# A change to a kernel

A Trainium2 kernel in Tile. Each change is traced through the code before it is run; then its result is given, and at the end why.

## The inputs

From the reference program:

~~~python
D_MODEL = 2048
BATCH = 1
SEQ = 256
DEPTH = 1
N_BRANCH = 4
BRANCH_WIDTH = 512
EPS = 1e-6
N_MOD = 6
DA_HEADS = 4
DA_QK_DIM = 64
DA_V_DIM = 128
Q_BLOCK = 128
N_BUCKETS = 32
MAX_DISTANCE = 128
ML_HEADS = 4
ML_DIM = 128
ML_CONV = 4
GLA_HEADS = 4
GLA_DK = 64
GLA_DV = 128
GLA_RANK = 16
GLA_TAU = 16.0
CHUNK = 64
S5_CH = 16
S5_GROUPS = BRANCH_WIDTH // S5_CH
S5_STATE = 64
FFN_HIDDEN = -(-(8 * D_MODEL) // (3 * 256)) * 256
DA_QK_W = DA_HEADS * 2 * DA_QK_DIM
DA_V_W = DA_HEADS * DA_V_DIM
ML_W = ML_HEADS * ML_DIM
GLA_K_W = GLA_HEADS * GLA_DK
GLA_V_W = GLA_HEADS * GLA_DV
IN_SPLITS = (DA_QK_W, DA_QK_W, DA_V_W,
             ML_W, ML_W, ML_W, ML_W, ML_HEADS, ML_HEADS,
             GLA_K_W, GLA_K_W, GLA_V_W, GLA_V_W, GLA_RANK,
             BRANCH_WIDTH)
IN_WIDTH = sum(IN_SPLITS)
kernel_name = 'hybrid_gated_parallel_mixer_trunk'
~~~

The reference program's inputs, by name, type and shape:

~~~text
x: float32 [1, 256, 2048]
c: float32 [1, 2048]
ada_w: float32 [1, 2048, 12288]
ada_b: float32 [1, 12288]
norm_g: float32 [1, 4, 2048]
w_in: float32 [1, 2048, 5656]
rel_bias: float32 [32, 4]
diff_lambda: float32 [1, 4, 64]
ml_conv: float32 [1, 4, 1024]
ml_gate_b: float32 [1, 2, 4]
gla_wa2: float32 [1, 16, 256]
gla_ba: float32 [1, 256]
s5_a_re: float32 [1, 32, 64]
s5_a_im: float32 [1, 32, 64]
s5_log_dt: float32 [1, 32]
s5_b_re: float32 [1, 32, 64, 16]
s5_b_im: float32 [1, 32, 64, 16]
s5_c_re: float32 [1, 32, 16, 64]
s5_c_im: float32 [1, 32, 16, 64]
s5_d: float32 [1, 32, 16]
s5_glu_w: float32 [1, 512, 512]
s5_glu_b: float32 [1, 512]
w_branch: float32 [1, 4, 512, 2048]
w_gate: float32 [1, 4, 2048, 2048]
b_gate: float32 [1, 4, 2048]
w_out: float32 [1, 2048, 2048]
ffn_w_in: float32 [1, 2048, 11264]
ffn_w_out: float32 [1, 5632, 2048]
~~~

## The kernel

This version passes the check below.

~~~python
import math
from contextlib import ExitStack
import numpy as np
import concourse.bass as bass
import concourse.tile as tile
from concourse import mybir
from concourse._compat import with_exitstack
F32 = mybir.dt.float32
F32R = mybir.dt.float32r
I32 = mybir.dt.int32
AF = mybir.ActivationFunctionType
ALU = mybir.AluOpType
AX = mybir.AxisListType
PSUM = bass.MemoryType.PSUM
DRAM = bass.MemoryType.DRAM
P = 128
SEQ = 256
D = 2048
NK = D // P
HID = 5632
NJ = HID // P
EPS = 1e-6
LAM_INIT = 0.8 - 0.6 * math.exp(-0.3 * 0)
ROUNDS = (4, 4, 4, 4)
CH = 1024
NB = 4
NR = 3
NF4 = 15
NA = 4
HP = 300
SER = 3
AW = (0,1)*6
NPRE = 1
AR = (0.5, 0.5, 0.5, 0.5)
AB = 1
NATIVE = ()
S5R = (0.67, 0.67, 0.67, 0.67)
NLEAD = 4
GROUPS = ("gl_r", "gl_v", "da_q", "da_k", "da_v", "s5_u", "ml_q", "ml_k", "ml_v", "ml_o", "gl_qk")
TOKEN_MAJOR = ("da_v", "ml_v", "ml_o", "gl_v", "gl_r")
NEG = -1.0e30
MAGIC = 12582912.0
TWO_PI = 2.0 * math.pi
PI_LO = 3.1415925
VP = {}
_o = 0
for _n, _w in (("ada_b", 96), ("norm_g", 64), ("b_gate", 64), ("glu_b", 4), ("s5_d", 4), ("gla_ba", 2),
               ("conv", 32), ("a_re", 16), ("a_im", 16), ("log_dt", 16), ("ml_gb", 2)):
    VP[_n] = (_o, _o + _w)
    _o += _w
VPW = _o
@with_exitstack
def trunk(ctx: ExitStack, tc: tile.TileContext, A: dict, out: bass.AP, dbg=None):
    nc = tc.nc
    ve, se, te, sy = nc.vector, nc.scalar, nc.tensor, nc.sync
    def tt(o, a, b, op):
        return ve.tensor_tensor(out=o, in0=a, in1=b, op=op)
    def ts(o, a, s1, s2, op0, op1=None):
        if op1 is None:
            return ve.tensor_scalar(out=o, in0=a, scalar1=s1, scalar2=None, op0=op0)
        return ve.tensor_scalar(out=o, in0=a, scalar1=s1, scalar2=s2, op0=op0, op1=op1)
    def stt(o, a, s, b, op0, op1, accum=None):
        return ve.scalar_tensor_tensor(out=o, in0=a, scalar=s, in1=b, op0=op0, op1=op1, accum_out=accum)
    def act(o, i, f, bias=None, scale=None, accum=None):
        kw = {}
        if bias is not None:
            kw["bias"] = bias
        if scale is not None:
            kw["scale"] = scale
        if accum is not None:
            kw["accum_out"] = accum
        return se.activation(out=o, in_=i, func=f, **kw)
    def mm(o, l, r, start, stop):
        return te.matmul(o, lhsT=l, rhs=r, start=start, stop=stop, skip_group_check=True)
    def tap(name, ap):
        if dbg is not None and name in dbg:
            sy.dma_start(dbg[name], ap)
    MUL, ADD, SUB, MAX, MIN = ALU.mult, ALU.add, ALU.subtract, ALU.max, ALU.min
    cp = ctx.enter_context(tc.tile_pool(name="cp", bufs=1))
    ring = ctx.enter_context(tc.tile_pool(name="ring", bufs=1))
    hxp = ctx.enter_context(tc.tile_pool(name="hxp", bufs=NK))
    pmm = ctx.enter_context(tc.tile_pool(name="pmm", bufs=4, space=PSUM))
    pmx = ctx.enter_context(tc.tile_pool(name="pmx", bufs=2, space=PSUM))
    ps5 = ctx.enter_context(tc.tile_pool(name="ps5", bufs=1, space=PSUM))
    def mmtile():
        return pmm.tile([P, 512], F32, name="mmt", tag="mmt")
    def mxtile():
        return pmx.tile([P, 512], F32, name="mxt", tag="mxt")
    early = [None]
    def load(src, ada=False):
        if ada and early[0] is not None:
            raw = early[0].tile([P, 2048], F32, name="raw0", tag="raw0", bufs=NA)
        else:
            raw = ring.tile([P, 2048], F32, name="raw", tag="raw", bufs=NR)
        w = src.shape[-1]
        sy.dma_start(raw[:, :w], src)
        return raw[:, :w]
    def split(raw, pool=None, nb=NB):
        pool = pool or ring
        parts = []
        for h in range(0, raw.shape[-1], CH):
            s = raw[:, h : min(h + CH, raw.shape[-1])]
            n = s.shape[-1]
            hi = pool.tile([P, CH], F32R, name="whi", tag="whi", bufs=nb)
            lo = pool.tile([P, CH], F32R, name="wlo", tag="wlo", bufs=nb)
            se.copy(hi[:, :n], s)
            tt(lo[:, :n], s, hi[:, :n].bitcast(F32), SUB)
            parts.append((hi, lo))
        def get(off, width):
            hi, lo = parts[off // CH]
            o = off % CH
            return hi[:, o : o + width], lo[:, o : o + width]
        return get
    def weights(src, pool=None, nb=NB):
        return split(load(src), pool, nb)
    cb = cp.tile([P, D], F32, name="cb")
    vp = cp.tile([P, VPW], F32, name="vp")
    ones = cp.tile([P, P], F32, name="ones")
    ve.memset(ones, 1.0)
    epst = cp.tile([P, 1], F32, name="epst")
    ve.memset(epst, EPS)
    def V(name):
        a, b = VP[name]
        return vp[:, a:b]
    mixers = ExitStack()
    f4 = mixers.enter_context(tc.tile_pool(name="f4", bufs=NF4))
    first = ExitStack()
    fp = first.enter_context(tc.tile_pool(name="fp", bufs=1))
    early[0] = fp
    def f4t(name):
        return f4.tile([P, 4, 256], F32, name=name, tag="f4")
    for q in range(2):
        t = f4t("crow").rearrange("p a b -> p (a b)")
        sy.dma_start(t[0:1, :], A["c_row"][:, q * 1024 : q * 1024 + 1024])
        for b in range(2):
            ps = mmtile()
            mm(ps, ones[0:1, :], t[0:1, b * 512 : b * 512 + 512], True, True)
            c = q * 1024 + b * 512
            act(cb[:, c : c + 512], ps, AF.Silu)
    ada = cp.tile([P, 96], F32, name="ada")
    def ada_tile(v, j):
        raw = load(A["ada"][v, j], ada=True)
        col = ada[:, v * 16 + j : v * 16 + j + 1]
        stt(raw, raw, 1.0, cb, MUL, MUL, accum=col)
        if v > 1 and j == 15:
            tt(ada[:, v * 16 : v * 16 + 16], ada[:, v * 16 : v * 16 + 16], vp[:, v * 16 : v * 16 + 16], ADD)
    todo = [(v, j) for v in (2, 3, 4) for j in range(NK)]
    def take_ada(n):
        for _ in range(n):
            if todo:
                ada_tile(*todo.pop(0))
    for j in range(NPRE):
        ada_tile(0, j)
        ada_tile(1, j)
    sy.dma_start(vp, A["vp"])
    xq = []
    for q in range(4):
        t = f4t(f"xT{q}")
        sy.dma_start(t, A["xT"][:, 4 * q : 4 * q + 4, :])
        xq.append(t)
    pss = mxtile()
    for q in range(4):
        sq = f4t("sq")
        act(sq, xq[q], AF.Square)
        for k in range(4):
            mm(pss[:, :256], ones, sq[:, k, :], q == 0 and k == 0, q == 3 and k == 3)
    rb = fp.tile([P, 256], F32, name="rb")
    act(rb, pss[:, :256], AF.Sqrt, bias=epst, scale=1.0 / D)
    ve.reciprocal(out=rb, in_=rb)
    amul = cp.tile([P, 32], F32, name="amul")
    hx = []
    def chunks():
        for j in range(NK):
            for v in range(2):
                if j >= NPRE:
                    ada_tile(v, j)
                    yield
            x = xq[j // 4][:, j % 4, :]
            tt(ada[:, j : 32 : 16], ada[:, j : 32 : 16], vp[:, j : 32 : 16], ADD)
            t = hxp.tile([P, 512], F32R, name="hx", tag="hx")
            a = amul[:, j : j + 1]
            stt(a, ada[:, 16 + j : 17 + j], 1.0, vp[:, 96 + j : 97 + j], ADD, MUL)
            stt(x, x, a, rb, MUL, MUL)
            act(x, x, AF.Identity, bias=ada[:, j : j + 1])
            se.copy(t[:, 0:256], x)
            tt(t[:, 256:512], x, t[:, 0:256].bitcast(F32), SUB)
            hx.append(t)
            yield
    chunk_steps = chunks()
    def mm3(o, whl, xhl, start, stop):
        wh, wl = whl
        mm(o, wh, xhl[:, 0:256], start, False)
        mm(o, wh, xhl[:, 256:512], False, False)
        mm(o, wl, xhl[:, 0:256], False, stop)
    def mm3t(o, whl, xhl, tok, start, stop):
        wh, wl = whl
        xh = xhl[:, tok * P : tok * P + P]
        xl = xhl[:, 256 + tok * P : 256 + tok * P + P]
        mm(o, xh, wh, start, False)
        mm(o, xh, wl, False, False)
        mm(o, xl, wh, False, stop)
    proj = {}
    held = {"gl_r": [mxtile(), mxtile()],
            "gl_v": [ps5.tile([P, 512], F32, name="hs0", tag="ys"), ps5.tile([P, 512], F32, name="hs1", tag="bu")]}
    small = cp.tile([P, 256], F32, name="small")
    def group_mm(gname, banks, get, ks, f, l):
        for b in range(2):
            if gname in TOKEN_MAJOR:
                for i, (o, k) in enumerate(ks):
                    mm3t(banks[b], get(o * 512, 512), hx[k], b, f and i == 0, l and i == len(ks) - 1)
            else:
                for n in range(2):
                    for i, (o, k) in enumerate(ks):
                        mm3(banks[b][:, n * 256 : n * 256 + 256], get(o * 512 + (2 * b + n) * P, P),
                            hx[k], f and n == 0 and i == 0, l and i == len(ks) - 1)
    def group_out(gname, banks, first):
        if first:
            proj[gname] = f4t(gname)
        flat = proj[gname].rearrange("p a b -> p (a b)")
        for b in range(2):
            dst = flat[:, b * 512 : b * 512 + 512]
            if first:
                se.copy(dst, banks[b])
            else:
                tt(dst, banks[b], dst, ADD)
    def need(j):
        while len(hx) <= j:
            next(chunk_steps)
    k0 = 0
    for r, kr in enumerate(ROUNDS):
        last = r == len(ROUNDS) - 1
        ahead = 0 if last else 3 * ROUNDS[r + 1]
        rest = GROUPS
        if r == 0:
            lead, rest = GROUPS[:NLEAD], GROUPS[NLEAD:]
            lb = {g: held[g] if g in held else [mmtile(), mmtile()] for g in lead}
            for ka in range(0, kr, 2):
                kb = min(ka + 2, kr)
                need(kb - 1)
                for g, gname in enumerate(lead):
                    get = weights(A["w_in0"][g][:, ka * 512 : kb * 512])
                    group_mm(gname, lb[gname], get, [(k - ka, k) for k in range(ka, kb)], ka == 0, kb == kr)
            for gname in lead:
                if gname not in held:
                    group_out(gname, lb[gname], True)
        need(k0 + kr - 1)
        for i, gname in enumerate(rest):
            g = GROUPS.index(gname)
            gets = [weights(A[f"w_in{r}"][g][:, c : min(c + 2048, kr * 512)]) for c in range(0, kr * 512, 2048)]
            def get(off, width):
                return gets[off // 2048](off % 2048, width)
            keep = gname in held
            banks = held[gname] if keep else [mmtile(), mmtile()]
            group_mm(gname, banks, get, [(k, k0 + k) for k in range(kr)], r == 0 or not keep, True)
            if not keep or last:
                group_out(gname, banks, r == 0 or keep)
            if last:
                take_ada(AW[i])
            for _ in range(ahead * (i + 1) // len(rest) - ahead * i // len(rest)):
                next(chunk_steps)
        get = weights(A[f"w_sm{r}"])
        bank = mmtile()
        for k in range(kr):
            mm3(bank[:, :256], get(k * P, P), hx[k0 + k], k == 0, k == kr - 1)
        if r == 0:
            se.copy(small, bank[:, :256])
        else:
            tt(small, bank[:, :256], small, ADD)
        k0 += kr
    for n in GROUPS:
        tap(n, proj[n])
    tap("small", small)
    tap("ada", ada)
    first.close()
    early[0] = None
    mt = mixers.enter_context(tc.tile_pool(name="mt", bufs=2, reuse_waits="tile"))
    def A1(shape, name):
        return mt.tile(shape, F32, name=name, tag="A1", bufs=6)
    def A2(shape, name):
        return mt.tile(shape, F32, name=name, tag="A2", bufs=5)
    ident = cp.tile([P, P], F32, name="ident")
    sy.dma_start(ident, A["ident"])
    tri = mt.tile([P, P], F32, name="tri", tag="tri", bufs=1)
    sy.dma_start(tri, A["tri"])
    biasT = f4t("biasT")
    nlam = mt.tile([P, 1], F32, name="nlam", tag="nlam", bufs=1)
    dpool = mixers.enter_context(tc.tile_pool(name="dpool", bufs=1, space=DRAM))
    otag = {}
    def otile(i, h):
        t = mt.tile([P, 256], F32, name=f"o{i}{h}", tag="o", bufs=8)
        otag[i, h] = t
        return t
    def put_o(i, src):
        for h in range(4):
            ps = mxtile()
            for tb in range(2):
                te.transpose(ps[:, tb * P : tb * P + P], src[:, tb, h * P : h * P + P], ident)
            se.copy(otile(i, h), ps[:, 0:256])
            yield
    def rms_scale(ss, n, c):
        act(ss, ss, AF.Sqrt, bias=epst[: ss.shape[0]], scale=1.0 / n)
        ve.reciprocal(out=ss, in_=ss)
        if c != 1.0:
            ts(ss, ss, c, None, MUL)
    def mixer_da():
        oh = A2([33, 384], "oh")
        sy.dma_start(oh, A["onehot"])
        rl = mt.tile([33, 4], F32, name="rl", tag="rl", bufs=1)
        sy.dma_start(rl, A["relb"])
        flip = A1([P, P], "flip")
        sy.dma_start(flip, A["flip"])
        dl = A1([P, 256], "dl")
        sy.dma_start(dl, A["dlam"].broadcast_to([P, 256]))
        ps = mxtile()
        mm(ps[:4, :384], rl, oh, True, True)
        srow = A2([4, 384], "srow")
        se.copy(srow, ps[:4, :384])
        sd = dpool.tile([4, 384], F32, name="sd")
        sy.dma_start(sd, srow)
        hank = f4t("hank")
        src = bass.AP(tensor=sd.tensor, offset=sd.offset, ap=[[1, P], [384, 4], [1, 256]])
        sy.dma_start(hank, src)
        yield
        for hp in range(2):
            ps = mxtile()
            for n in range(2):
                mm(ps[:, n * 256 : n * 256 + 256], flip, hank[:, 2 * hp + n, :], n == 0, True)
            se.copy(biasT[:, 2 * hp : 2 * hp + 2, :].rearrange("p a b -> p (a b)"), ps)
        dv = dl.rearrange("p (a b d) -> p a b d", a=2, b=2)
        pr = A1([P, 2, 64], "pr")
        tt(pr, dv[:, :, 0, :], dv[:, :, 1, :], MUL)
        d2 = mt.tile([P, 2], F32, name="d2", tag="d2", bufs=1)
        ve.tensor_reduce(out=d2, in_=pr, axis=AX.X, op=ADD)
        act(d2, d2, AF.Exp)
        tt(nlam, d2[:, 1:2], d2[:, 0:1], SUB)
        ts(nlam, nlam, LAM_INIT, None, SUB)
        tap("biasT", biasT)
        yield
        q, k, v = proj["da_q"], proj["da_k"], proj["da_v"].rearrange("p a b -> p (a b)").rearrange(
            "p (t f) -> p t f", t=2)
        ob = f4t("oda").rearrange("p a b -> p (a b)").rearrange("p (t f) -> p t f", t=2)
        ss = mt.tile([P, 8], F32, name="ssa", tag="ssa", bufs=1)
        for h in range(4):
            L = [A2([P, 384], "lg") for _ in range(2)]
            st = mt.tile([P, 12], F32, name="st", tag="st")
            for m in range(2):
                ps = mxtile()
                pr = slice(m * 64, m * 64 + 64)
                mm(ps[:, 0:P], q[pr, h, 0:P], k[pr, h, 0:P], True, True)
                mm(ps[:, P:384], q[pr, h, P:256], k[pr, h, :], False, True)
                stt(L[m][:, 0:P], ps[:, 0:P], 0.125, biasT[:, h, P:256], MUL, ADD)
                stt(L[m][:, P:384], ps[:, P:384], 0.125, biasT[:, h, :], MUL, ADD)
            yield
            for tb, js in ((0, slice(0, P)), (1, slice(P, 384))):
                for m in range(2):
                    c = 2 * tb + m
                    ve.tensor_reduce(out=st[:, c : c + 1], in_=L[m][:, js], axis=AX.X, op=MAX, negate=True)
                    act(L[m][:, js], L[m][:, js], AF.Exp, bias=st[:, c : c + 1], accum=st[:, 4 + c : 5 + c])
            ve.reciprocal(out=st[:, 8:12], in_=st[:, 4:8])
            ts(st[:, 9:12:2], st[:, 9:12:2], nlam, None, MUL)
            yield
            for tb in range(2):
                J = P * (tb + 1)
                js = slice(0, P) if tb == 0 else slice(P, 384)
                c = 8 + 2 * tb
                ts(L[0][:, js], L[0][:, js], st[:, c : c + 1], None, MUL)
                stt(L[0][:, js], L[1][:, js], st[:, c + 1 : c + 2], L[0][:, js], MUL, ADD)
                pt = mxtile()
                for jb in range(tb + 1):
                    te.transpose(pt[:, jb * P : jb * P + P], L[0][:, (tb + jb) * P : (tb + jb) * P + P], ident)
                pT = A1([P, 256], "pT")
                se.copy(pT[:, :J], pt[:, :J])
                yield
                po = mxtile()
                for jb in range(tb + 1):
                    mm(po[:, :P], pT[:, jb * P : jb * P + P], v[:, jb, h * P : h * P + P], jb == 0, jb == tb)
                o = ob[:, tb, h * P : h * P + P]
                se.copy(o, po[:, :P])
                junk = A1([P, P], "jk")
                act(junk, o, AF.Square, accum=ss[:, tb * 4 + h : tb * 4 + h + 1])
            yield
        rms_scale(ss, P, 1.0 - LAM_INIT)
        o8 = ob.rearrange("p t (h e) -> p (t h) e", h=4)
        tt(o8, o8, ss.unsqueeze(2).broadcast_to([P, 8, P]), MUL)
        tap("o_a", ob)
        yield
        yield from put_o(0, ob)
    def log_sigmoid(z, e):
        act(e, z, AF.Abs)
        act(e, e, AF.Exp, scale=-1.0)
        act(e, e, AF.Ln, bias=1.0)
        stt(z, z, 0.0, e, MIN, SUB)
    def mixer_ml():
        sel = A2([4, 4, P], "sel")
        sy.dma_start(sel, A["sel"])
        qc, kc = f4t("mlqc"), f4t("mlkc")
        for src, dst, t0 in ((proj["ml_q"], qc, 0), (proj["ml_k"], kc, 4)):
            for j in range(4):
                w = V("conv")[:, (t0 + j) * 4 : (t0 + j) * 4 + 4]
                act(dst[:, j, :], src[:, j, :], AF.Copy, scale=w[:, 3:4])
                for s in (1, 2, 3):
                    stt(dst[:, j, s:], src[:, j, : 256 - s], w[:, 3 - s : 4 - s], dst[:, j, s:], MUL, ADD)
                yield
            act(dst, dst, AF.Silu)
            yield
        so = proj["ml_o"]
        act(so, so, AF.Sigmoid)
        ps = mxtile()
        mm(ps[:4, 0:256], ident[:, 0:4], small, True, True)
        mm(ps[:4, 256:512], ident[:, 4:8], small, False, True)
        gb = V("ml_gb")
        u = A1([4, 256], "mlu")
        lf = A1([4, 256], "mlf")
        act(u, ps[:4, 0:256], AF.Identity, bias=gb[:4, 0:1])
        act(lf, ps[:4, 256:512], AF.Identity, bias=gb[:4, 1:2])
        log_sigmoid(lf, A1([4, 256], "mle"))
        yield
        cm = A1([4, 256], "mcm")
        Bc = A1([4, 256], "mB")
        zr4 = A1([4, 256], "mz")
        ve.memset(zr4, 0.0)
        ve.tensor_tensor_scan(out=Bc, data0=zr4, data1=lf, initial=0.0, op0=ADD, op1=ADD)
        tt(u, u, Bc, SUB)
        ve.tensor_tensor_scan(out=cm, data0=zr4, data1=u, initial=0.0, op0=ADD, op1=MAX)
        tt(Bc, Bc, cm, ADD)
        act(Bc, Bc, AF.Exp, scale=-1.0)
        yield
        psc = mxtile()
        for b in range(2):
            mm(psc[:, b * 4 : b * 4 + 4], u[:, b * P : b * P + P], ident[:4, 0:4], b == 0, True)
        for b in range(2):
            mm(psc[:, 8 + b * 4 : 12 + b * 4], Bc[:, b * P : b * P + P], ident[:4, 0:4], False, True)
        col = mt.tile([P, 16], F32, name="mcol", tag="mcol", bufs=1)
        se.copy(col, psc[:, 0:16])
        yield
        v = proj["ml_v"].rearrange("p a b -> p (a b)").rearrange("p (t f) -> p t f", t=2)
        sov = so.rearrange("p a b -> p (a b)").rearrange("p (t f) -> p t f", t=2)
        ob = f4t("oml").rearrange("p a b -> p (a b)").rearrange("p (t f) -> p t f", t=2)
        trib = tri.unsqueeze(1).broadcast_to([P, 4, P])
        for hp in range(2):
            pb = mxtile()
            for n in range(2):
                mm(pb[:, n * 256 : n * 256 + 256], sel[:, 2 * hp + n, :], cm, n == 0, True)
            M = A2([P, 4, P], "mM")
            tt(M, pb.rearrange("p (a b) -> p a b", b=P), trib, ADD)
            E = []
            for n in range(2):
                h = 2 * hp + n
                e = A2([P, 384], "mE")
                act(e[:, 0:128], M[:, 2 * n, :], AF.Exp, bias=col[:, h : h + 1])
                act(e[:, 128:256], pb[:, n * 256 + 128 : n * 256 + 256], AF.Exp, bias=col[:, h : h + 1])
                act(e[:, 256:384], M[:, 2 * n + 1, :], AF.Exp, bias=col[:, 4 + h : 5 + h])
                E.append(e)
            yield
            for n in range(2):
                h = 2 * hp + n
                e = E[n]
                ps = mxtile()
                mm(ps[:, 0:256], kc[:, h, 0:P], qc[:, h, :], True, True)
                mm(ps[:, 256:384], kc[:, h, P:256], qc[:, h, P:256], False, True)
                stt(e, ps[:, 0:384], float(P) ** -0.5, e, MUL, MUL)
                yield
                nm = mxtile().rearrange("p (t f) -> p t f", t=2)
                hs = slice(h * P, h * P + P)
                mm(nm[:, 0, 0:P], e[:, 0:128], v[:, 0, hs], True, True)
                mm(nm[:, 0, P : P + 1], e[:, 0:128], ones[:, 0:1], False, True)
                mm(nm[:, 1, 0:P], e[:, 128:256], v[:, 0, hs], False, False)
                mm(nm[:, 1, 0:P], e[:, 256:384], v[:, 1, hs], False, True)
                mm(nm[:, 1, P : P + 1], e[:, 128:256], ones[:, 0:1], False, False)
                mm(nm[:, 1, P : P + 1], e[:, 256:384], ones[:, 0:1], False, True)
                dn = mt.tile([P, 2], F32, name="mdn", tag="mdn")
                act(dn, nm[:, :, P], AF.Abs)
                tt(dn, dn, col[:, 8 + h : 16 : 4], MAX)
                ve.reciprocal(out=dn, in_=dn)
                for tb in range(2):
                    stt(ob[:, tb, hs], nm[:, tb, 0:P], dn[:, tb : tb + 1], sov[:, tb, hs], MUL, MUL)
                yield
        tap("o_b", ob)
        yield from put_o(1, ob)
    def mixer_gl():
        act(proj["gl_r"], proj["gl_r"], AF.Silu)
        wa = A1([P, 256], "wa")
        sy.dma_start(wa, A["wa2"])
        masks = f4t("gmask").rearrange("p a b -> p (a b)").rearrange("p (l j) -> p l j", l=8)
        sy.dma_start(masks, A["gmask"])
        ps = mxtile()
        for n in range(2):
            mm(ps[:, n * 256 : n * 256 + 256], wa[:, n * P : n * P + P], small, n == 0, True)
        z = A2([P, 512], "gz")
        for n in range(2):
            act(z[:, n * 256 : n * 256 + 256], ps[:, n * 256 : n * 256 + 256], AF.Identity,
                bias=V("gla_ba")[:, n : n + 1])
        log_sigmoid(z, A2([P, 512], "gle"))
        yield
        bc = A2([P, 512], "gbc")
        zero = A1([P, 256], "gzero")
        ve.memset(zero, 0.0)
        for n in range(2):
            ve.tensor_tensor_scan(out=bc[:, n * 256 : n * 256 + 256], data0=zero,
                                  data1=z[:, n * 256 : n * 256 + 256], initial=0.0, op0=ADD, op1=ADD)
        qk = proj["gl_qk"].rearrange("p a b -> p (a b)")
        v = proj["gl_v"].rearrange("p a b -> p (a b)").rearrange("p (t f) -> p t f", t=2)
        att = f4t("gatt").rearrange("p a b -> p (a b)").rearrange("p (r h j) -> p r h j", r=2, h=4)
        ve.memset(att, 0.0)
        atx = A2([P, 2, 2, P], "gatx")
        yield
        def products(ks, qs, L):
            w = P if L in (0, P) else P // 2
            for par in range(2):
                ps = mxtile()[:, : 4 * w].rearrange("p (h j) -> p h j", j=w)
                pr = slice(par * 64, par * 64 + 64)
                if L == P:
                    for hh in range(2):
                        mm(ps[:, hh, :], ks[pr, hh * 256 : hh * 256 + P], qs[pr, hh * P : hh * P + P], hh == 0, True)
                    se.copy(atx[:, par], ps[:, 0:2, :])
                    continue
                for c in range(4):
                    mm(ps[:, c, :], ks[pr, c * P : c * P + P], qs[pr, c * w : c * w + w], c == 0, True)
                o, m = att[:, par], masks[:, 6 - int(math.log2(L)) if L else 7, :]
                if L:
                    o = o.rearrange("p h (n l) -> p h n l", l=2 * L)[:, :, :, L:]
                    m = m.rearrange("p (n l) -> p n l", l=2 * L)[:, :, L:]
                    ps = ps.rearrange("p h (n l) -> p h n l", l=L)
                m = m.bitcast(I32).unsqueeze(1)
                ve.copy_predicated(out=o, mask=m.broadcast_to([P, 4] + list(m.shape[2:])), data=ps)
        products(qk[:, 512:1024], qk[:, 0:512], 0)
        yield
        for L in (128, 64, 32, 16, 8, 4, 2, 1):
            E = A2([P, 512], "gE")
            bv, ev, qv, kv = (t.rearrange("p (n l) -> p n l", l=2 * L)
                              for t in (bc, E, qk[:, 0:512], qk[:, 512:1024]))
            tt(ev, bv, bv[:, :, L - 1 : L].broadcast_to([P, 256 // L, 2 * L]), SUB)
            act(ev[:, :, L:], ev[:, :, L:], AF.Exp, scale=1.0 / 16.0)
            act(ev[:, :, :L], ev[:, :, :L], AF.Exp, scale=-1.0 / 16.0)
            qe = A1([P, 256], "gqe")
            tt(qe.rearrange("p (n l) -> p n l", l=L), qv[:, :, L:], ev[:, :, L:], MUL)
            tt(ev[:, :, :L], kv[:, :, :L], ev[:, :, :L], MUL)
            yield
            products(E, qe, L)
            yield
        ob = f4t("ogl").rearrange("p a b -> p (a b)").rearrange("p (t f) -> p t f", t=2)
        rr = proj["gl_r"].rearrange("p a b -> p (a b)").rearrange("p (t f) -> p t f", t=2)
        for tb in range(2):
            ps = mxtile()
            for h in range(4):
                hs = slice(h * P, h * P + P)
                mm(ps[:, hs], att[:, h % 2, (h // 2) * 2 + tb, :], v[:, tb, hs], h == 0, tb == 0)
                if tb == 1:
                    mm(ps[:, hs], atx[:, h % 2, h // 2, :], v[:, 0, hs], False, True)
            ss = mt.tile([P, 4], F32, name="gss", tag="gss")
            for h in range(4):
                junk = A1([P, P], "jk")
                act(junk, ps[:, h * P : h * P + P], AF.Square, scale=0.125, accum=ss[:, h : h + 1])
            rms_scale(ss, P, 0.125)
            for h in range(4):
                hs = slice(h * P, h * P + P)
                stt(ob[:, tb, hs], ps[:, hs], ss[:, h : h + 1], rr[:, tb, hs], MUL, MUL)
            yield
        tap("o_c", ob)
        yield from put_o(2, ob)
    def mixer_s5():
        sp = mt.tile([P, 20, 16], F32, name="sp", tag="sp", bufs=1)
        are, aim, ldt = V("a_re"), V("a_im"), V("log_dt")
        (dt, mag, th, k_, r_, si, co, t0, t1, den, nr, ni, fr, fi, ph, pl, t2, t3) = (sp[:, i, :] for i in range(18))
        act(dt, ldt, AF.Exp)
        tt(mag, dt, are, MUL)
        act(mag, mag, AF.Exp)
        tt(th, dt, aim, MUL)
        ts(k_, th, 1.0 / TWO_PI, MAGIC, MUL, ADD)
        ts(k_, k_, MAGIC, None, SUB)
        c1 = 6.28125
        c2 = float(np.array(int(np.float32(TWO_PI - c1).view(np.int32)) & ~0xFFF, np.int32).view(np.float32))
        c3 = TWO_PI - c1 - c2
        stt(r_, k_, -c1, th, MUL, ADD)
        stt(r_, k_, -c2, r_, MUL, ADD)
        stt(r_, k_, -c3, r_, MUL, ADD)
        ts(r_, r_, PI_LO, -PI_LO, MIN, MAX)
        act(si, r_, AF.Sin)
        act(t0, r_, AF.Abs)
        hp = mt.tile([P, 1], F32, name="hp", tag="hp", bufs=1)
        ve.memset(hp, math.pi / 2)
        act(co, t0, AF.Sin, bias=hp, scale=-1.0)
        yield
        ts(ph, r_, 1.0 / TWO_PI, 192.0, MUL, ADD)
        ts(ph, ph, 192.0, None, SUB)
        stt(pl, ph, -c1, r_, MUL, ADD)
        stt(pl, ph, -c2, pl, MUL, ADD)
        stt(pl, ph, -c3, pl, MUL, ADD)
        ts(pl, pl, 1.0 / TWO_PI, None, MUL)
        stt(nr, co, 1.0, mag, MUL, MUL)
        ts(nr, nr, -1.0, None, ADD)
        tt(ni, si, mag, MUL)
        tt(den, are, are, MUL)
        tt(t0, aim, aim, MUL)
        tt(den, den, t0, ADD)
        ve.reciprocal(out=den, in_=den)
        tt(fr, nr, are, MUL)
        tt(t0, ni, aim, MUL)
        tt(fr, fr, t0, ADD)
        tt(fr, fr, den, MUL)
        tt(fi, ni, are, MUL)
        tt(t0, nr, aim, MUL)
        tt(fi, fi, t0, SUB)
        tt(fi, fi, den, MUL)
        yield
        iota = mt.tile([P, 256], F32, name="iota", tag="iota", bufs=1)
        sy.dma_start(iota, A["iota"])
        u = proj["s5_u"]
        z = u
        def sbt(shape, name):
            return mt.tile(shape, F32, name=name, tag="sb", bufs=5)
        for n in range(4):
            bd = sbt([P, 2, 4, 32], "bd")
            sy.dma_start(bd, A["s5_b"][:, :, 4 * n : 4 * n + 4, :])
            cd = sbt([P, 2, 4, 32], "cd")
            sy.dma_start(cd, A["s5_c"][:, :, 4 * n : 4 * n + 4, :])
            ts(cd[:, 1], cd[:, 1], -1.0, None, MUL)
            frb = fr[:, 4 * n : 4 * n + 4].unsqueeze(2).broadcast_to([P, 4, 32])
            fib = fi[:, 4 * n : 4 * n + 4].unsqueeze(2).broadcast_to([P, 4, 32])
            ba = sbt([P, 2, 4, 32], "ba")
            bb = sbt([P, 2, 4, 32], "bb")
            for c in range(2):
                tt(ba[:, c], bd[:, c], frb, MUL)
                tt(bb[:, c], bd[:, 1 - c], fib, MUL)
            tt(ba[:, 0], ba[:, 0], bb[:, 0], SUB)
            tt(ba[:, 1], ba[:, 1], bb[:, 1], ADD)
            bbT = sbt([P, 2, P], "bbT")
            pb = ps5.tile([P, 2, 256], F32, name="bu", tag="bu")
            for c in range(2):
                te.transpose(pb[:, c, 0:P], ba[:, c].rearrange("p t f -> p (t f)"), ident)
            se.copy(bbT, pb[:, :, 0:P])
            yield
            ys = ps5.tile([P, 256], F32, name="ys", tag="ys")
            for ii in range(4):
                i = 4 * n + ii
                rows = slice(ii * 32, ii * 32 + 32)
                cs = mt.tile([P, 2, 256], F32, name="cs", tag="cs")
                fx = mt.tile([P, 256], F32, name="fx", tag="fx", bufs=1)
                ts(fx, iota, ph[:, i : i + 1], MAGIC, MUL, ADD)
                ts(fx, fx, MAGIC, None, SUB)
                stt(fx, iota, ph[:, i : i + 1], fx, MUL, SUB)
                stt(fx, iota, pl[:, i : i + 1], fx, MUL, ADD)
                ts(fx, fx, 0.5, -0.5, MIN, MAX)
                act(cs[:, 1], fx, AF.Sin, scale=2 * PI_LO)
                act(fx, fx, AF.Abs)
                act(cs[:, 0], fx, AF.Sin, bias=hp, scale=-2 * PI_LO)
                if i == 0:
                    tap("cs0", cs)
                bu = ps5.tile([P, 2, 256], F32, name="bu", tag="bu")
                for c in range(2):
                    mm(bu[:, c, :], bbT[rows, c, :], u[rows, n, :], c == 0, True)
                Cb = cs[:, 0:1, :].broadcast_to([P, 2, 256])
                Sb = cs[:, 1:2, :].broadcast_to([P, 2, 256])
                pc = mt.tile([P, 2, 256], F32, name="pc", tag="s5w", bufs=4)
                pq = mt.tile([P, 2, 256], F32, name="pq", tag="s5w", bufs=4)
                tt(pc, bu, Cb, MUL)
                tt(pq, bu, Sb, MUL)
                tt(pc[:, 0], pc[:, 0], pq[:, 1], ADD)
                tt(pc[:, 1], pc[:, 1], pq[:, 0], SUB)
                zz = mt.tile([P, 2, 256], F32, name="zz", tag="s5w", bufs=4)
                mg = mag[:, i : i + 1].broadcast_to([P, 256])
                for c in range(2):
                    ve.tensor_tensor_scan(out=zz[:, c, :], data0=mg, data1=pc[:, c, :], initial=0.0,
                                          op0=MUL, op1=ADD)
                yield
                xc = mt.tile([P, 2, 256], F32, name="xc", tag="s5w", bufs=4)
                xs = mt.tile([P, 2, 256], F32, name="xs", tag="s5w", bufs=4)
                tt(xc, zz, Cb, MUL)
                tt(xs, zz, Sb, MUL)
                tt(xc[:, 0], xc[:, 0], xs[:, 1], SUB)
                tt(xc[:, 1], xc[:, 1], xs[:, 0], ADD)
                for c in range(2):
                    mm(ys[rows, :], cd[:, c, ii, :], xc[:, c, :], c == 0, c == 1)
                yield
            stt(z[:, n, :], u[:, n, :], V("s5_d")[:, n : n + 1], ys, MUL, ADD)
            tap(f"y{n}", z[:, n, :])
            act(z[:, n, :], z[:, n, :], AF.Gelu_apprx_tanh)
            yield
        gw = load(A["glu_w"])
        for n in range(4):
            pg = mxtile()
            for k in range(4):
                mm(pg[:, :256], gw[:, k * 512 + n * P : k * 512 + n * P + P], z[:, k, :], k == 0, k == 3)
            sg = mt.tile([P, 256], F32, name="sg", tag="fx", bufs=1)
            act(sg, pg[:, :256], AF.Sigmoid, bias=V("glu_b")[:, n : n + 1])
            tt(otile(3, n), sg, z[:, n, :], MUL)
            yield
    done = [0]
    adacc = [0]
    sig = {}
    def gate_unit(i, n):
        if n % 4 == 0:
            sig[i, n // 4] = f4t(f"sig{i}{n // 4}")
        get = weights(A["w_gate"][i, n])
        if n % 2 == 0:
            gate_unit.bank = mmtile()
        bank = gate_unit.bank[:, (n % 2) * 256 : (n % 2) * 256 + 256]
        for k in range(NK):
            mm3(bank, get(k * P, P), hx[k], k == 0 and n % 2 == 0, k == NK - 1)
        act(sig[i, n // 4][:, n % 4, :], bank, AF.Identity, bias=V("b_gate")[:, i * 16 + n : i * 16 + n + 1])
        if n == NK - 1:
            for q in range(4):
                act(sig[i, q], sig[i, q], AF.Sigmoid)
    merged = []
    osplit = {}
    def branch_unit(i, ng):
        native = i in NATIVE
        if native:
            raw = load(A["w_branch"][i, ng])
        else:
            if ng == 0:
                for k in range(4):
                    tag, n = ("s5w", 4) if i == 3 else ("A2", 5)
                    t = mt.tile([P, 512], F32R, name="os", tag=tag, bufs=n)
                    se.copy(t[:, 0:256], otag[i, k])
                    tt(t[:, 256:512], otag[i, k], t[:, 0:256].bitcast(F32), SUB)
                    osplit[i, k] = t
            get = weights(A["w_branch"][i, ng])
        take_ada(AB)
        for b in range(2):
            bank = mmtile()
            for n in range(2):
                for k in range(4):
                    c = k * 512 + (2 * b + n) * P
                    o = bank[:, n * 256 : n * 256 + 256]
                    f = n == 0 and k == 0
                    if native:
                        mm(o, raw[:, c : c + P], otag[i, k], f, k == 3)
                    else:
                        mm3(o, get(c, P), osplit[i, k], f, k == 3)
            s = sig[i, ng].rearrange("p a b -> p (a b)")[:, b * 512 : b * 512 + 512]
            tt(s, bank, s, MUL)
            if i > 0:
                m = sig[0, ng].rearrange("p a b -> p (a b)")[:, b * 512 : b * 512 + 512]
                tt(m, m, s, ADD)
            if i == 3:
                for n in range(2):
                    t = hxp.tile([P, 512], F32R, name="mx", tag="hx")
                    merged.append(t)
                    mv = m[:, n * 256 : n * 256 + 256]
                    se.copy(t[:, 0:256], mv)
                    tt(t[:, 256:512], mv, t[:, 0:256].bitcast(F32), SUB)
    def chain(*gs):
        for g in gs:
            yield from g
    serial, s5 = chain(mixer_da(), mixer_ml(), mixer_gl()), mixer_s5()
    def drive(g, steps):
        for _ in range(steps):
            if next(g, "end") == "end":
                return
    def until(g, i):
        while (i, 3) not in otag:
            next(g)
    def gates(i):
        for n in range(NK):
            gate_unit(i, n)
            drive(serial, SER)
            done[0] += S5R[i]
            while done[0] >= 1:
                done[0] -= 1
                drive(s5, 1)
            adacc[0] += AR[i]
            while adacc[0] >= 1:
                adacc[0] -= 1
                take_ada(1)
    gates(0)
    gates(1)
    until(serial, 1)
    for i in range(2):
        for ng in range(4):
            branch_unit(i, ng)
    gates(2)
    until(serial, 2)
    for ng in range(4):
        branch_unit(2, ng)
    gates(3)
    until(s5, 3)
    for ng in range(4):
        branch_unit(3, ng)
    for i in range(4):
        tap(f"mg{i}", sig[0, i])
    mixers.close()
    late = ctx.enter_context(tc.tile_pool(name="late", bufs=1, reuse_waits="tile"))
    x1 = []
    for tok in range(2):
        x1.append(late.tile([P, D], F32, name=f"x1_{tok}"))
    rowd = ctx.enter_context(tc.tile_pool(name="rowd", bufs=2, space=DRAM))
    def gate_row(v, gidx):
        g = cp.tile([P, 16], F32, name=f"gcol{v}")
        tt(g, ada[:, v * 16 : v * 16 + 16], V("norm_g")[:, gidx * 16 : gidx * 16 + 16], MUL)
        ps = mxtile()
        te.transpose(ps[:16, :P], g, ident)
        gt = cp.tile([16, P], F32, name=f"grow{v}", tag="grow")
        se.copy(gt, ps[:16, :P])
        row = rowd.tile([16, P], F32, name=f"rowd{v}", tag="rowd")
        sy.dma_start(row, gt)
        return row.rearrange("a b -> (a b)").unsqueeze(0)
    hid_stack = ExitStack()
    mid = hid_stack.enter_context(tc.tile_pool(name="mid", bufs=1, reuse_waits="tile"))
    gm = mid.tile([P, D], F32, name="gm")
    sy.dma_start(gm, gate_row(2, 1).broadcast_to([P, D]))
    mixt = [mid.tile([P, D], F32, name=f"mixt{tok}") for tok in range(2)]
    def sqsum(src, dst):
        j = mid.tile([P, 512], F32, name="sqj", tag="sqj", bufs=1)
        act(j, src, AF.Square, accum=dst)
    def token_major(src, xhl, nkq, cg, out_fn, ahead=1, pool=None, nb=NB):
        banks = [mmtile(), mmtile()]
        kq = 0
        while kq < nkq:
            n = ahead if kq == nkq - ahead else 1
            take_ada(1)
            gets = [weights(src[cg, kq + i], pool, nb) for i in range(n)]
            for tok in range(2):
                for i in range(n):
                    for k in range(4):
                        mm3t(banks[tok], gets[i](k * 512, 512), xhl[4 * (kq + i) + k], tok,
                             kq + i == 0 and k == 0, kq + i == nkq - 1 and k == 3)
                if kq + n == nkq:
                    out_fn(tok, banks[tok])
            kq += n
    st1 = [mid.tile([P, 12], F32, name=f"st1_{tok}") for tok in range(2)]
    h2 = []
    def residual(tok):
        st = st1[tok]
        ve.tensor_reduce(out=st[:, 4:5], in_=st[:, 0:4], axis=AX.X, op=ADD)
        rms_scale(st[:, 4:5], D, 1.0)
        for q in range(4):
            cs_ = slice(q * 512, q * 512 + 512)
            stt(x1[tok][:, cs_], mixt[tok][:, cs_], st[:, 4:5], x1[tok][:, cs_], MUL, ADD)
            act(mixt[tok][:, cs_], x1[tok][:, cs_], AF.Square, accum=st[:, 5 + q : 6 + q])
        ve.tensor_reduce(out=st[:, 9:10], in_=st[:, 5:9], axis=AX.X, op=ADD)
        rms_scale(st[:, 9:10], D, 1.0)
        tap(f"x1_{tok}", x1[tok])
    def second_norm(tok):
        st = st1[tok]
        for q in range(4):
            cs_ = slice(q * 512, q * 512 + 512)
            ts(mixt[tok][:, cs_], x1[tok][:, cs_], st[:, 9:10], None, MUL)
            ps = mxtile()
            for i in range(4):
                te.transpose(ps[:, i * P : i * P + P], mixt[tok][:, (4 * q + i) * P : (4 * q + i) * P + P], ident)
            for i in range(4):
                j = 4 * q + i
                if tok == 0:
                    h2.append(hxp.tile([P, 512], F32R, name=f"h2_{j}", tag="hx"))
                hf = mid.tile([P, P], F32, name="hf2", tag="hf2", bufs=2)
                ts(hf, ps[:, i * P : i * P + P], amul[:, 16 + j : 17 + j], ada[:, 48 + j : 49 + j], MUL, ADD)
                hi = h2[j][:, tok * P : tok * P + P]
                se.copy(hi, hf)
                tt(h2[j][:, 256 + tok * P : 256 + tok * P + P], hf, hi.bitcast(F32), SUB)
    def mix_out(cg):
        cs_ = slice(cg * 512, cg * 512 + 512)
        def f(tok, bank):
            if cg < 3:
                sqsum(bank, st1[tok][:, cg : cg + 1])
                tt(mixt[tok][:, cs_], bank, gm[:, cs_], MUL)
                return
            with tc.high_priority(offset=HP * tok):
                sqsum(bank, st1[tok][:, cg : cg + 1])
                tt(mixt[tok][:, cs_], bank, gm[:, cs_], MUL)
                residual(tok)
            second_norm(tok)
        return f
    for cg in range(4):
        if cg in (1, 2):
            sy.dma_start(x1[cg - 1], A["x_tok"][cg - 1])
        if cg < 3:
            token_major(A["w_out"], merged, 4, cg, mix_out(cg))
        else:
            take_ada(len(todo))
            stt(amul[:, 16:32], ada[:, 64:80], 1.0, vp[:, 96 + 32 : 96 + 48], ADD, MUL)
            token_major(A["w_out"], merged, 4, cg, mix_out(cg), 4, mid, 8)
        if cg == 0:
            act(st1[0][:, 11:12], st1[0][:, 0:1], AF.Sqrt)
    hid_stack.close()
    hp_ = ctx.enter_context(tc.tile_pool(name="hp", bufs=1, reuse_waits="tile"))
    hid = []
    for j in range(NJ):
        bank = mmtile()
        gets = [weights(A["ffn_in"][j, s]) for s in range(2)]
        order = [(k, s) for s in range(2) for k in range(NK)] if j else [(k, s) for k in range(NK) for s in range(2)]
        for k, s in order:
            mm3(bank[:, s * 256 : s * 256 + 256], gets[s](k * P, P), h2[k], s == 0 and k == 0, k == NK - 1)
        sa = hp_.tile([P, 256], F32, name="sa", tag="sa", bufs=2)
        act(sa, bank[:, 0:256], AF.Silu)
        tt(sa, bank[:, 256:512], sa, MUL)
        t = hp_.tile([P, 512], F32R, name=f"hid{j}")
        se.copy(t[:, 0:256], sa)
        tt(t[:, 256:512], sa, t[:, 0:256].bitcast(F32), SUB)
        hid.append(t)
        if j % 2 == 0 and j // 2 < NK:
            ada_tile(5, j // 2)
    grow = gate_row(5, 3)
    gf = []
    for q in range(4):
        t = hxp.tile([P, 512], F32, name="gf", tag="hx")
        sy.dma_start(t, grow[:, q * 512 : q * 512 + 512].broadcast_to([P, 512]))
        gf.append(t)
    st2 = [cp.tile([P, 6], F32, name=f"st2_{tok}") for tok in range(2)]
    yt = {}
    def ffn_out(cg):
        def f(tok, bank):
            jt = hxp.tile([P, 512], F32, name="jt", tag="hx")
            act(jt, bank, AF.Square, accum=st2[tok][:, cg : cg + 1])
            y = hxp.tile([P, 512], F32, name="yt", tag="hx")
            tt(y, bank, gf[cg], MUL)
            yt[tok, cg] = y
        return f
    for cg in range(4):
        token_major(A["ffn_out"], hid, NJ // 4, cg, ffn_out(cg), 2 if cg == 3 else 1)
        if cg == 0:
            act(st2[0][:, 5:6], st2[0][:, 0:1], AF.Sqrt)
    for tok in range(2):
        rs = st2[tok][:, 4:5]
        ve.tensor_reduce(out=rs, in_=st2[tok][:, 0:4], axis=AX.X, op=ADD)
        rms_scale(rs, D, 1.0)
        for cg in range(4):
            xs = x1[tok][:, cg * 512 : cg * 512 + 512]
            stt(xs, yt[tok, cg], rs, xs, MUL, ADD)
            (sy if cg % 2 == 0 else se).dma_start(out[tok, :, cg * 512 : cg * 512 + 512], xs)
def layout(i):
    f = np.float32
    c_ = np.ascontiguousarray
    a = {}
    x = np.asarray(i["x"], f)[0]
    a["x_tok"] = c_(x.reshape(2, P, D))
    a["xT"] = c_(x.T.reshape(NK, P, SEQ).transpose(1, 0, 2))
    a["c_row"] = c_(np.asarray(i["c"], f).reshape(1, D))
    a["ada"] = c_(np.asarray(i["ada_w"], f)[0].T.reshape(6, NK, P, D))
    def fm(v, n):
        return np.asarray(v, f).reshape(n, P).T
    def st(v):
        return np.asarray(v, f).reshape(16, P).T
    vp = np.zeros((P, VPW), f)
    def put(name, arr):
        s, e = VP[name]
        vp[: arr.shape[0], s:e] = arr
    put("ada_b", fm(i["ada_b"], 96))
    put("norm_g", fm(i["norm_g"], 64))
    put("b_gate", fm(i["b_gate"], 64))
    put("glu_b", fm(i["s5_glu_b"], 4))
    put("s5_d", fm(i["s5_d"], 4))
    put("gla_ba", fm(i["gla_ba"], 2))
    put("conv", np.asarray(i["ml_conv"], f)[0].reshape(4, 8, P).transpose(2, 1, 0).reshape(P, 32))
    put("a_re", st(i["s5_a_re"]))
    put("a_im", st(i["s5_a_im"]))
    put("log_dt", st(np.repeat(np.asarray(i["s5_log_dt"], f).reshape(32, 1), 64, axis=1)))
    put("ml_gb", np.asarray(i["ml_gate_b"], f)[0].T)
    a["vp"] = vp
    w = np.asarray(i["w_in"], f)[0]
    start = {"da_q": 0, "da_k": 512, "da_v": 1024, "ml_q": 1536, "ml_k": 2048, "ml_v": 2560, "ml_o": 3072,
             "gl_qk": 3592, "gl_v": 4104, "gl_r": 4616, "s5_u": 5144}
    sm = np.zeros((D, P), f)
    sm[:, 0:8] = w[:, 3584:3592]
    sm[:, 8:24] = w[:, 5128:5144]
    k0 = 0
    for r, kr in enumerate(ROUNDS):
        rows = slice(k0 * P, (k0 + kr) * P)
        a[f"w_in{r}"] = np.stack([w[rows, start[g] : start[g] + 512].reshape(kr, P, 512).transpose(1, 0, 2)
                                  .reshape(P, kr * 512) for g in GROUPS])
        a[f"w_sm{r}"] = c_(sm[rows].reshape(kr, P, P).transpose(1, 0, 2).reshape(P, kr * P))
        k0 += kr
    a["w_gate"] = c_(np.asarray(i["w_gate"], f)[0].reshape(4, NK, P, NK, P).transpose(0, 3, 2, 1, 4)
                     .reshape(4, NK, P, D))
    a["w_branch"] = c_(np.asarray(i["w_branch"], f)[0].reshape(4, 4, P, 4, 512).transpose(0, 3, 2, 1, 4)
                       .reshape(4, 4, P, D))
    a["w_out"] = c_(np.asarray(i["w_out"], f)[0].reshape(4, 4, P, 4, 512).transpose(3, 0, 2, 1, 4)
                    .reshape(4, 4, P, D))
    a["ffn_in"] = c_(np.asarray(i["ffn_w_in"], f)[0].reshape(NK, P, 2, NJ, P).transpose(3, 2, 1, 0, 4)
                     .reshape(NJ, 2, P, D))
    a["ffn_out"] = c_(np.asarray(i["ffn_w_out"], f)[0].reshape(11, 4, P, 4, 512).transpose(3, 0, 2, 1, 4)
                      .reshape(4, 11, P, D))
    a["glu_w"] = c_(np.asarray(i["s5_glu_w"], f)[0].reshape(4, P, 512).transpose(1, 0, 2).reshape(P, D))
    wa = np.zeros((P, 256), f)
    wa[8:24] = np.asarray(i["gla_wa2"], f)[0]
    a["wa2"] = wa
    a["dlam"] = c_(np.asarray(i["diff_lambda"], f).reshape(1, 256))
    a["relb"] = np.concatenate([np.asarray(i["rel_bias"], f), np.full((1, 4), NEG, f)])
    def bd(v, chan_first):
        v = np.asarray(v, f)[0]
        v = v.transpose(0, 2, 1) if chan_first else v
        o = np.zeros((P, 16, 32), f)
        for t in range(16):
            for g in range(2):
                o[g * 64 : g * 64 + 64, t, g * 16 : g * 16 + 16] = v[2 * t + g]
        return o
    a["s5_b"] = np.stack([bd(i["s5_b_re"], False), bd(i["s5_b_im"], False)], axis=1)
    a["s5_c"] = np.stack([bd(i["s5_c_re"], True), bd(i["s5_c_im"], True)], axis=1)
    a["ident"] = np.eye(P, dtype=f)
    a["flip"] = c_(np.eye(P, dtype=f)[::-1])
    jj, tt_ = np.meshgrid(np.arange(P), np.arange(P), indexing="ij")
    a["tri"] = np.where(jj <= tt_, 0.0, NEG).astype(f)
    gm = np.zeros((P, 8, P), f)
    for li, L in enumerate((64, 32, 16, 8, 4, 2, 1)):
        gm[:, li, :] = ((jj < tt_) & (jj // (2 * L) == tt_ // (2 * L)) & (jj // L != tt_ // L)).astype(f)
    gm[:, 7, :] = np.eye(P, dtype=f)
    a["gmask"] = gm
    sel = np.zeros((4, 4, P), f)
    for h in range(4):
        sel[h, h, :] = -1.0
    a["sel"] = sel
    n = 255 - np.arange(384)
    nf = np.maximum(n, 1).astype(f)
    big = 16 + (np.log(nf / f(16)) / f(math.log(8.0)) * f(16)).astype(np.int32)
    bucket = np.where(n < 16, n, np.minimum(big, 31))
    oh = np.zeros((33, 384), f)
    for m in range(384):
        oh[32 if n[m] < 0 else bucket[m], m] = 1.0
    a["onehot"] = oh
    a["iota"] = np.broadcast_to(np.arange(256, dtype=f), (P, 256)).copy()
    return a
def kernel(**inputs):
    import concourse.bacc as _bacc
    from concourse.bass_utils import run_bass_kernel_spmd as _run
    nc = _bacc.Bacc("TRN2", target_bir_lowering=False, num_devices=1)
    host = layout(inputs)
    arrays, aps = {}, {}
    for name, arr in host.items():
        arrays[f"in_{name}"] = arr
        aps[name] = nc.dram_tensor(f"in_{name}", arr.shape, F32, kind="ExternalInput").ap()
    out = nc.dram_tensor("out_x", (2, P, D), F32, kind="ExternalOutput").ap()
    with tile.TileContext(nc) as tc:
        trunk(tc, aps, out)
    r = _run(nc, [arrays], core_ids=[0])
    return r.results[0]["out_x"].reshape(1, SEQ, D)
~~~

## The check

Each version is built for the chip and then run in the instruction-level simulator with its race detector on. The run must end, and the outputs must be finite and agree with the reference within bounds. A version can fail by a data race, a semaphore race, a deadlock, NaN or inf, wrong values, a read of memory that it has not written, or a refusal by the build. The simulator fills memory that was never written with NaN and refuses most reads of bytes that still belong to an earlier tile. Tile gives a tile its slot at its first write; tiles of one tag take their slots in the order in which the code first writes them, while other ready work may be reordered; a deadlock over slots is found when the kernel is built.

## Change 1, to the kernel above

~~~diff
--- before.py
+++ after.py
@@ -28,8 +28,17 @@
 NF4 = 15
 NA = 4
 HP = 300
+WP = 0
+NX = 1
+BA1 = 4
+BA2 = 4
+BO = 8
+BSB = 4
+BCS = 1
+ACH = 1024
+VCH = 1024
 SER = 3
-AW = (0,1)*6
+AW = (0, 1) * 6
 NPRE = 1
 AR = (0.5, 0.5, 0.5, 0.5)
 AB = 1
@@ -95,16 +104,24 @@
         w = src.shape[-1]
         sy.dma_start(raw[:, :w], src)
         return raw[:, :w]
+    wide, turn = [None], [0]
     def split(raw, pool=None, nb=NB):
-        pool = pool or ring
         parts = []
         for h in range(0, raw.shape[-1], CH):
             s = raw[:, h : min(h + CH, raw.shape[-1])]
             n = s.shape[-1]
-            hi = pool.tile([P, CH], F32R, name="whi", tag="whi", bufs=nb)
-            lo = pool.tile([P, CH], F32R, name="wlo", tag="wlo", bufs=nb)
-            se.copy(hi[:, :n], s)
-            tt(lo[:, :n], s, hi[:, :n].bitcast(F32), SUB)
+            turn[0] += 1
+            more = pool is None and wide[0] is not None and turn[0] % (NB + NX) >= NB
+            p, bufs = (wide[0], NX) if more else (pool or ring, nb)
+            hi = p.tile([P, CH], F32R, name="whi", tag="whi", bufs=bufs)
+            lo = p.tile([P, CH], F32R, name="wlo", tag="wlo", bufs=bufs)
+            with tc.high_priority(offset=WP):
+                for c in range(0, n, ACH):
+                    e = min(c + ACH, n)
+                    se.copy(hi[:, c:e], s[:, c:e])
+                for c in range(0, n, VCH):
+                    e = min(c + VCH, n)
+                    tt(lo[:, c:e], s[:, c:e], hi[:, c:e].bitcast(F32), SUB)
             parts.append((hi, lo))
         def get(off, width):
             hi, lo = parts[off // CH]
@@ -124,6 +141,8 @@
         return vp[:, a:b]
     mixers = ExitStack()
     f4 = mixers.enter_context(tc.tile_pool(name="f4", bufs=NF4))
+    if NX:
+        wide[0] = mixers.enter_context(tc.tile_pool(name="wide", bufs=NX))
     first = ExitStack()
     fp = first.enter_context(tc.tile_pool(name="fp", bufs=1))
     early[0] = fp
@@ -275,9 +294,9 @@
     early[0] = None
     mt = mixers.enter_context(tc.tile_pool(name="mt", bufs=2, reuse_waits="tile"))
     def A1(shape, name):
-        return mt.tile(shape, F32, name=name, tag="A1", bufs=6)
+        return mt.tile(shape, F32, name=name, tag="A1", bufs=BA1)
     def A2(shape, name):
-        return mt.tile(shape, F32, name=name, tag="A2", bufs=5)
+        return mt.tile(shape, F32, name=name, tag="A2", bufs=BA2)
     ident = cp.tile([P, P], F32, name="ident")
     sy.dma_start(ident, A["ident"])
     tri = mt.tile([P, P], F32, name="tri", tag="tri", bufs=1)
@@ -287,7 +306,7 @@
     dpool = mixers.enter_context(tc.tile_pool(name="dpool", bufs=1, space=DRAM))
     otag = {}
     def otile(i, h):
-        t = mt.tile([P, 256], F32, name=f"o{i}{h}", tag="o", bufs=8)
+        t = mt.tile([P, 256], F32, name=f"o{i}{h}", tag="o", bufs=BO)
         otag[i, h] = t
         return t
     def put_o(i, src):
@@ -608,7 +627,7 @@
         u = proj["s5_u"]
         z = u
         def sbt(shape, name):
-            return mt.tile(shape, F32, name=name, tag="sb", bufs=5)
+            return mt.tile(shape, F32, name=name, tag="sb", bufs=BSB)
         for n in range(4):
             bd = sbt([P, 2, 4, 32], "bd")
             sy.dma_start(bd, A["s5_b"][:, :, 4 * n : 4 * n + 4, :])
@@ -634,7 +653,7 @@
             for ii in range(4):
                 i = 4 * n + ii
                 rows = slice(ii * 32, ii * 32 + 32)
-                cs = mt.tile([P, 2, 256], F32, name="cs", tag="cs")
+                cs = mt.tile([P, 2, 256], F32, name="cs", tag="cs", bufs=BCS)
                 fx = mt.tile([P, 256], F32, name="fx", tag="fx", bufs=1)
                 ts(fx, iota, ph[:, i : i + 1], MAGIC, MUL, ADD)
                 ts(fx, fx, MAGIC, None, SUB)
@@ -710,7 +729,7 @@
         else:
             if ng == 0:
                 for k in range(4):
-                    tag, n = ("s5w", 4) if i == 3 else ("A2", 5)
+                    tag, n = ("s5w", 4) if i == 3 else ("A2", BA2)
                     t = mt.tile([P, 512], F32R, name="os", tag=tag, bufs=n)
                     se.copy(t[:, 0:256], otag[i, k])
                     tt(t[:, 256:512], otag[i, k], t[:, 0:256].bitcast(F32), SUB)
@@ -779,6 +798,7 @@
         branch_unit(3, ng)
     for i in range(4):
         tap(f"mg{i}", sig[0, i])
+    wide[0] = None
     mixers.close()
     late = ctx.enter_context(tc.tile_pool(name="late", bufs=1, reuse_waits="tile"))
     x1 = []
@@ -869,7 +889,7 @@
         else:
             take_ada(len(todo))
             stt(amul[:, 16:32], ada[:, 64:80], 1.0, vp[:, 96 + 32 : 96 + 48], ADD, MUL)
-            token_major(A["w_out"], merged, 4, cg, mix_out(cg), 4, mid, 8)
+            token_major(A["w_out"], merged, 4, cg, mix_out(cg), 4, mid, 8192 // CH)
         if cg == 0:
             act(st1[0][:, 11:12], st1[0][:, 0:1], AF.Sqrt)
     hid_stack.close()
~~~

### Trace

1. The hunks in order.
 - Constants: `WP=0`, `NX=1`, `BA1=4`, `BA2=4`, `BO=8`, `BSB=4`, `BCS=1`, `ACH=VCH=1024`. `AW` has the same value.
 - `split`: every so often a `whi`/`wlo` pair comes from pool `wide`, the copies run in column loops, and they sit under `tc.high_priority(offset=WP)`.
 - New SBUF pool `wide` inside `mixers`, opened after `f4` and before `fp`.
 - Tags in `mt`: `A1` 6→4, `A2` 5→4 (also for `os`), `o` stays 8, `sb` 5→4, `cs` 2→1.
 - `wide[0] = None` before `mixers.close()`.
 - The mid-pool argument `8192 // CH`.

2. `split` by hand. For a 2048-wide raw, h is 0 and 1024 and n=1024. `range(0, 1024, 1024)` gives one trip, c=0, e=1024, so there is one `se.copy` and one subtract covering exactly the bytes of before. For the `w_sm` load of 512 columns, e=min(1024, 512)=512. All bytes that `get` hands out are written. `offset=0` is a value that `mix_out` already passes, as `HP * tok` with tok=0.

3. Who takes `wide`? `turn[0] % 5 >= 4` holds for splits 4, 9, 14 and so on. One weights call makes at most two splits, and in the mixers phase `gets` holds one call because kr*512=2048. Can two live halves want the one wide slot? The next user is five splits later, at least two weights calls further on, and the earlier pair is released after its own group's matmuls, which do not depend on the later call. There is no cycle. A half in `wide` next to one in `ring` is addressed by `parts[off // CH]`, which stores the tile itself, so the pool does not matter.

4. Is `wide` used after it closes? `wide[0] = None` stands before `mixers.close()`, so `token_major` and `ffn_in` splits go to `pool or ring`. `ffn_in` holds two weights, four splits, against NB=4, all in ring. The mid call passes `8192 // 1024 = 8`, the same number as before. Pools nest: `f4`, `wide`, `fp`; `fp` closes before `mt` opens, and `mixers` unwinds in reverse.

5. Space, per partition and padded to 32 B, because the total is near the limit.
 - `cp`: 8192+1280+512+32+384+128+1024+512+64+64+512+64 = 12768.
 - `ring`: 24576+32768 = 57344. `hxp`: 32768. `f4`: 15*4096 = 61440. `wide`: 8192. Subtotal 172512.
 - `mt`: A1 4096, A2 8192, o 8192, s5w 8192, sb 4096, cs 2048, sp 1280, iota 1024, fx 1024, tri 512, the small ones 480, in all 39136.
 - Sum 211648. The Trainium skill gives 224 KiB active less a 16 KiB scratch, about 208 KiB. So about 1,200 B remain.
 - The `first` phase has 172512 + 32768 + 1024 = 206304, which is less.
 - The mid phase is unchanged: 102880+16384+8192+16384+2048+128+1024+65536 = 212576, larger than the new sum. The space question closes.

6. Tag `A1` with 4 slots, in `mixer_ml`. First writes run u, lf, mle, zr4, Bc, cm. After `log_sigmoid` mle is dead. `ve.memset(zr4, 0.0)` takes the fourth slot; Bc takes mle's, leaving u, lf, zr4, Bc. The Bc scan is lf's last reader. cm takes lf's slot: u, zr4, Bc, cm. That is exactly four, and each new tile waits only for earlier work. In `mixer_da`, flip, dl and pr make three, and pT and jk are short-lived. In `mixer_gl`, wa, gzero, gqe and jk are short-lived too. Closed.

7. Tag `A2` with 4 slots, in `mixer_ml`: sel, mM, mE, mE makes four for hp=0. At hp=1, `pb` needs no A2 slot, and mM takes the first mM's slot, free once both e tiles have read it. The new mE tiles take the slots of heads 0 and 1, whose last readers are the `nm` matmuls. No wait points forward.

8. `A2` in `mixer_gl`: first writes are gz, gle, gbc, gE (L=128), gatx (in `products`), then gE seven times. Long-lived are gbc and gatx; gz dies at the scan, gle at `stt`. One slot is left beside each live gE. Would strict rotation put a gE on gbc? With five slots the old code would have met that as well, while slots are allocated from a free pool, so a dead slot is taken. In `mixer_da`, oh and srow die before two `lg` tiles per head.

9. `A2` for `os`. Serial has 27+27+25=79 steps, and gates 0 and 1 drive up to 96, so gl is traced completely before `branch_unit(0, 0)`. `put_o(2)` needs `o` slots 9 to 12 of 8, which wait for the readers of `otag[0, k]`, the `os` copies of branch 0. Do those wait on `put_o(2)`? They need four A2 slots; gbc is last read by the `ev` subtraction, gatx by the tb=1 matmuls, gE by `products`, all ahead of `put_o(2)`. Blocked `put_o(2)` holds both `mxt` banks, but branch units use `mmt`. `os` for i=1 takes all four slots after branch 0's last matmuls, which wait on branch 0's own `os` tiles, gates and weights. The i=2 set follows likewise, and `o` for the s5 branch takes slots freed by i=1. No cycle.

10. Tag `sb` with 4 slots: bd, cd, ba, bb fill them; bbT takes bd's or bb's once the sums are done. For n=1, old cd and bbT are live, the new bd and cd fill two, and the new ba waits for the old bbT or cd, last read by the `bu` and `ys` matmuls of n=0. Those precede it and need no `sb` slot. The same holds through n=3.

11. Tag `cs` with 1 slot: for i+1 the Sin into `cs[:, 1]` waits until `xs` and `xc` of trip i have read Sb and Cb. Trip i needs fx only before that point, and fx(i+1) is written after fx(i) is read. Its `s5w` tiles are written earlier in code than anything of trip i+1. This slows work but closes.

12. Forecast: no wrong value is in view, since all operations and operands keep their bytes. The riskiest places are the exact fit of four `A1` tiles in `mixer_ml`, closed by the Bc scan being lf's last reader, and the `os` set against `put_o(2)`, closed by branch units using only `mmt` and A2 slots freed earlier. The space margin of about 1,200 B is thin, but the sum is below the unchanged mid phase. A pass is expected.

Verdict before the run: it passes the check (chance of passing: 88 in 100).

### Result

The version passed the check.

## Why change 1 passed

A near version deadlocked:

~~~text
DeadlockException: Deadlock detected!
Tile o12_4401 (needed by I-4402, InstTensorCopy from kernel.py::311) is waiting for a slot of tag 'o' of pool 'mt' (bufs=6); all of that tag's slots are held by o00_3494, o01_3571, o02_3576, o03_3581, o10_4324, o11_4396.
Tile mxt_4478 (needed by I-4479, InstMatmult from kernel.py::82) is waiting for a slot of tag 'mxt' (without tag= or offset=, a tile's tag is its name) of pool 'pmx' (bufs=2); all of that tag's slots are held by mxt_4398, mxt_4403.
[cut]
~~~

From that version to this one:

~~~diff
--- before.py
+++ after.py
@@ -30,9 +30,10 @@
 HP = 300
 WP = 0
-BA1 = 6
-BA2 = 5
-BO = 6
-BSB = 5
-BCS = 2
+NX = 1
+BA1 = 4
+BA2 = 4
+BO = 8
+BSB = 4
+BCS = 1
 ACH = 1024
 VCH = 1024
@@ -104,12 +105,15 @@
         sy.dma_start(raw[:, :w], src)
         return raw[:, :w]
+    wide, turn = [None], [0]
     def split(raw, pool=None, nb=NB):
-        pool = pool or ring
         parts = []
         for h in range(0, raw.shape[-1], CH):
             s = raw[:, h : min(h + CH, raw.shape[-1])]
             n = s.shape[-1]
-            hi = pool.tile([P, CH], F32R, name="whi", tag="whi", bufs=nb)
-            lo = pool.tile([P, CH], F32R, name="wlo", tag="wlo", bufs=nb)
+            turn[0] += 1
+            more = pool is None and wide[0] is not None and turn[0] % (NB + NX) >= NB
+            p, bufs = (wide[0], NX) if more else (pool or ring, nb)
+            hi = p.tile([P, CH], F32R, name="whi", tag="whi", bufs=bufs)
+            lo = p.tile([P, CH], F32R, name="wlo", tag="wlo", bufs=bufs)
             with tc.high_priority(offset=WP):
                 for c in range(0, n, ACH):
@@ -138,4 +142,6 @@
     mixers = ExitStack()
     f4 = mixers.enter_context(tc.tile_pool(name="f4", bufs=NF4))
+    if NX:
+        wide[0] = mixers.enter_context(tc.tile_pool(name="wide", bufs=NX))
     first = ExitStack()
     fp = first.enter_context(tc.tile_pool(name="fp", bufs=1))
@@ -793,4 +799,5 @@
     for i in range(4):
         tap(f"mg{i}", sig[0, i])
+    wide[0] = None
     mixers.close()
     late = ctx.enter_context(tc.tile_pool(name="late", bufs=1, reuse_waits="tile"))
~~~

The tightest spot is tag `o`. The near version has `BO = 6`, this one `BO = 8`, the count the kernel had before. `until(serial, 1)` stands ahead of `branch_unit(0, 0)`, so o00 to o03 and o10 to o13, eight tiles, are written in code before the first `os` copies that free any. With eight slots `put_o(1)` never waits.

With six, the message shows o12_4401 waiting while o00 to o03, o10 and o11 hold every slot, and mxt_4398 and mxt_4403 hold both `mxt` slots. Those two are likely the transposes for o12 and o13. The matmul wanting mxt_4478 is likely the first of `mixer_gl`, whose output feeds `gz`. `gz` and later `A2` tiles are written in code before the `os` tiles of branch 0, which use `A2` too. So `os` waits for `mixer_gl`, that for `mxt`, that for `o`, and `o` for `os`.

Here only `put_o(2)` can wait on `o` for work written later in code. All `A2` work of `mixer_gl` precedes it, and branches use `mmt`, so the `os` copies run and free slots. The deciding rule, first writes within one tag in code order, is stated with the check. Whether `BO = 8` alone would mend the near version was not run.

On a chip. No chip run of this version is shown, and a pass in the simulator leaves that open.

The trace in hindsight. The forecast was right. Step 9 decided it: 27+27+25=79 serial steps against 96 driven, `put_o(2)` as the blocked group, `os` freed by earlier `A2` work, and `mmt` kept apart from `mxt`. Its "slots 9 to 12 of 8" means that o0 and o1 together fill exactly eight slots, which is what the near version lacked.

The recount of step 5 agrees: 211648 of about 212,800 bytes, and 212576 in the mid phase. The pass settles the open doubts on four `A1`, four `A2`, four `sb` and one `cs` slot, and on the one-slot `wide` pool, for the build and simulator.

To carry over. When a change sets a tag's `bufs`, count the tiles written in code before the first reader that frees one. Where they exceed the slots, check whether that reader waits, through another tag's write order or held PSUM slots, on work behind the blocked tile.
